# A change to a kernel

A Trainium2 kernel in Tile for eight cores. Each change is traced through the code before it is run; then its result is given, and at the end why.

## The inputs

From the reference program:

~~~python
D_MODEL = 1024
BATCH = 1
SEQ = 512
DEPTH = 1
N_FOURIER_GROUPS = 4
FOURIER_GROUP_DIM = 128
FOURIER_WIDTH = N_FOURIER_GROUPS * FOURIER_GROUP_DIM
DIL_PATTERNS = ((128, 1), (512, 4), (2048, 16))
N_DIL_GROUPS = 3
HEADS_PER_DIL_GROUP = 4
DIL_HEAD_DIM = 64
DIL_HEADS = N_DIL_GROUPS * HEADS_PER_DIL_GROUP
DIL_WIDTH = DIL_HEADS * DIL_HEAD_DIM
DIL_OUT_WIDTH = HEADS_PER_DIL_GROUP * DIL_HEAD_DIM
MEM_LEN = 256
MEM_HEADS = 4
MEM_HEAD_DIM = 128
MEM_WIDTH = MEM_HEADS * MEM_HEAD_DIM
N_BRANCHES = 3
COL_A_END = FOURIER_WIDTH
COL_B_END = COL_A_END + 3 * DIL_WIDTH
COL_C_END = COL_B_END + MEM_WIDTH
COL_TOTAL = COL_C_END + N_BRANCHES * D_MODEL
REL_BUCKETS = 32
REL_MAX_DIST = 1024
PEER_HEADS = 8
PEER_KEYS = 128
PEER_EXPERTS = PEER_KEYS * PEER_KEYS
PEER_QUERY_DIM = 128
PEER_HALF = PEER_QUERY_DIM // 2
PEER_TOPK = 16
PEER_CHUNK = 128
ALPHA = (2.0 * DEPTH) ** 0.25
BETA = (8.0 * DEPTH) ** -0.25
LN_EPS = 1e-5
NEG_INF = -1e30
_drawn_inputs = setup_float32
def setup_float32(seed: int = 0) -> dict:
    key = jax.random.key(0)
    ks = jax.random.split(key, 24)
    f32 = jnp.float32
    def nrm(k, shape, scale):
        return jax.random.normal(k, shape, f32) * scale
    return {
        "x": nrm(ks[0], (BATCH, SEQ, D_MODEL), 1.0),
        "mem": nrm(ks[1], (BATCH, MEM_LEN, D_MODEL), 1.0),
        "rel_bias": nrm(ks[2], (REL_BUCKETS, DIL_HEADS), 0.5),
        "ln0_g": 1.0 + nrm(ks[3], (D_MODEL,), 0.02),
        "ln0_b": nrm(ks[4], (D_MODEL,), 0.02),
        "w_in": nrm(ks[5], (DEPTH, D_MODEL, COL_TOTAL), D_MODEL ** -0.5),
        "b_in": nrm(ks[6], (DEPTH, COL_TOTAL), 0.02),
        "w_a": nrm(ks[7], (DEPTH, FOURIER_WIDTH, D_MODEL), FOURIER_WIDTH ** -0.5),
        "w_b": nrm(ks[8], (DEPTH, DIL_OUT_WIDTH, D_MODEL), DIL_OUT_WIDTH ** -0.5),
        "w_c": nrm(ks[9], (DEPTH, MEM_WIDTH, D_MODEL), MEM_WIDTH ** -0.5),
        "w_mem_kv": nrm(ks[10], (DEPTH, D_MODEL, 2 * MEM_WIDTH), D_MODEL ** -0.5),
        "w_o": nrm(ks[11], (DEPTH, D_MODEL, D_MODEL), BETA * D_MODEL ** -0.5),
        "ln1_g": 1.0 + nrm(ks[12], (DEPTH, D_MODEL), 0.02),
        "ln1_b": nrm(ks[13], (DEPTH, D_MODEL), 0.02),
        "w_pq": nrm(ks[14], (DEPTH, D_MODEL, PEER_HEADS * PEER_QUERY_DIM), D_MODEL ** -0.5),
        "sub_keys1": nrm(ks[15], (DEPTH, PEER_KEYS, PEER_HALF), PEER_HALF ** -0.5),
        "sub_keys2": nrm(ks[16], (DEPTH, PEER_KEYS, PEER_HALF), PEER_HALF ** -0.5),
        "u_tab": nrm(ks[17], (DEPTH, PEER_EXPERTS, D_MODEL), D_MODEL ** -0.5),
        "v_tab": nrm(ks[18], (DEPTH, PEER_EXPERTS, D_MODEL), BETA),
        "ln2_g": 1.0 + nrm(ks[19], (DEPTH, D_MODEL), 0.02),
        "ln2_b": nrm(ks[20], (DEPTH, D_MODEL), 0.02),
    }
def setup_float32(seed=0):
    import zlib
    import numpy as np
    out = dict(_drawn_inputs(seed))
    spreads = {}
    factors = {'b_in': 3.191, 'ln2_g': 2.836, 'ln2_b': 2.949}
    for name, (base, spread) in spreads.items():
        noise = np.random.default_rng([zlib.crc32(name.encode()), seed]).standard_normal(out[name].shape)
        drawn = base * np.exp(spread * noise) if base else spread * noise
        out[name] = __import__('jax').numpy.asarray(drawn.astype(out[name].dtype))
    for name, factor in factors.items():
        out[name] = (out[name] * factor).astype(out[name].dtype)
    return out
def setup_inputs():
    return {k: jnp.asarray(v).astype(jnp.bfloat16) for k, v in setup_float32(0).items()}
~~~

## The kernel

This version passes the check below. Parts that the changes do not touch are left out, as marked.

~~~python
import math
import numpy as np
import ml_dtypes
import concourse.bass as bass
import concourse.tile as tile
from concourse import mybir, masks
BF = mybir.dt.bfloat16
F32 = mybir.dt.float32
U32 = mybir.dt.uint32
AF = mybir.ActivationFunctionType
ALU = mybir.AluOpType
AX = mybir.AxisListType
P = 128
ALPHA = 2.0 ** 0.25
EPS = 1e-5
GROUPS = [list(range(8))]
def input_shard_spec():
    ax = ("core_a", "core_b", "hbm")
    return {"u_tab": (None, ax, None), "v_tab": (None, ax, None)}
def _bucket(rel):
    half, max_exact = 16, 8
    ret = np.where(rel > 0, half, 0)
    n = np.abs(rel)
    nf = np.maximum(n, 1).astype(np.float32)
    large = max_exact + (
        np.log(nf / np.float32(max_exact)) / np.float32(math.log(1024 / max_exact)) * np.float32(half - max_exact)
    ).astype(np.int32)
    large = np.minimum(large, half - 1)
    return ret + np.where(n < max_exact, n, large)
def _onehot_table():
    t = np.zeros((33, 9, 256), np.float32)
    D = np.arange(256) - 127
# ... lines 33 to 49 left out
def _dft_seq():
    out = np.zeros((2, 128, 4, 2, 256), np.float64)
    pos = np.arange(512)
    tok = 4 * (pos % 128) + pos // 128
    for h in range(2):
        cols = tok[h * 256:(h + 1) * 256]
        for r in range(4):
            rows = tok[r * 128:(r + 1) * 128]
            ang = 2 * np.pi * ((rows[:, None] * cols[None, :]) % 512) / 512
            out[h, :, r, 0] = np.cos(ang) / math.sqrt(512)
            out[h, :, r, 1] = -np.sin(ang) / math.sqrt(512)
    return out.reshape(2, 128, 2048).astype(ml_dtypes.bfloat16)
def _const_bf():
    c = np.zeros((128, 640), np.float64)
    c[:, 0:128] = np.eye(128)
    c[:, 128:256] = np.arange(128)[None, :]
    a = np.arange(128)
    ang = 2 * np.pi * ((a[:, None] * a[None, :]) % 128) / 128
    c[:, 256:384] = np.cos(ang) / math.sqrt(128)
    c[:, 384:512] = np.sin(ang) / math.sqrt(128)
    c[:, 512:640] = np.eye(128)[::-1]
    return c.astype(ml_dtypes.bfloat16)
def kernel(tc, ins, outs):
    nc = tc.nc
    out = outs[0]
    PE, DVE, ACT, POOL, SP = nc.tensor, nc.vector, nc.scalar, nc.gpsimd, nc.sync
# ... lines 76 to 86 left out
    with es:
        per = es.enter_context(tc.sbuf_pool(name="per", bufs=1))
# ... lines 89 to 91 left out
        ps = es.enter_context(tc.psum_pool(name="ps", bufs=1))
        dram = es.enter_context(tc.tile_pool(name="dram", bufs=1, space=bass.MemoryType.DRAM))
        early_cm = tc.sbuf_pool(name="early", bufs=1)
        early = early_cm.__enter__()
        es.enter_context(tc.manual_schedule())
        def mm(shape=(P, 512), dt=F32, name="mm", bufs=4):
            return ps.tile(list(shape), dt, name=name, tag=name, bufs=bufs)
        def tpt():
            return mm([P, 1024], BF, "tp", 2)
        def a2a(outap, inap, **kw):
            with tc.collective(replica_groups=GROUPS, shared_outs=[outap], sems=1) as cc:
                (recv,) = cc.sems
                inc = cc.remote_dma_broadcast_einops(outap, inap, remote_sem=recv, **kw)
                cc.wait_inc(recv, inc, acquire=[outap])
        xr = x.rearrange("(i r) d -> r i d", r=4)
        xt = [early.tile([P, 1024], BF, name="xt%d" % r) for r in range(4)]
        for r in range(4):
            SP.dma_start(out=xt[r][:], in_=xr[r, :, :])
        cb = per.tile([P, 640], BF, name="cb")
        oht = early.tile([33, 9 * 256], BF, name="oht", tag="s1")
        ACT.dma_start(out=cb[:], in_=cbd[:, :])
        ACT.dma_start(out=oht[:], in_=ohd[:, :])
        ident = cb[:, 0:128]
# ... lines 115 to 117 left out
        rw = early.tile([32, P], BF, name="rw")
        rw2 = early.tile([32, P], BF, name="rw2")
        relb = early.tile([33, 3], BF, name="relb")
        mhalf = per.tile([P, 1], F32, name="mhalf")
        onesf = per.tile([P, P], F32, name="onesf")
        onesb = per.tile([P, P], BF, name="onesb")
        keys = per.tile([P, 2, P], BF, name="keys")
        POOL.memset(rw[:], 0.0)
        POOL.memset(relb[:], 1.0)
        POOL.memset(mhalf[:], -0.5)
        with nc.allow_non_contiguous_dma(reason="small bias columns"):
            POOL.dma_start(out=relb[0:32, :], in_=ins["rel_bias"][:, :].rearrange("b (g j) -> b g j", g=3)[:, :, bass.ds(u, 1)].rearrange("b g j -> b (g j)"))
        POOL.dma_start(out=rw[0:8, :], in_=ins["ln0_g"][:].rearrange("(k p) -> k p", p=P))
        POOL.dma_start(out=rw[8:16, :], in_=ins["ln0_b"][:].rearrange("(k p) -> k p", p=P))
        POOL.dma_start(out=rw[16:17, :], in_=b_in[0:512].rearrange("(g c) -> g c", g=4)[bass.ds(u, 1), :])
        POOL.dma_start(out=rw[17:18, :], in_=b_in[2816:3328].rearrange("(g c) -> g c", g=4)[bass.ds(u, 1), :])
        POOL.dma_start(out=rw[18:21, :], in_=b_in[3328:6400].rearrange("(s b c) -> s b c", b=3, s=8)[bass.ds(pid, 1), :, :].rearrange("s b c -> (s b) c"))
        POOL.dma_start(out=rw[21:30, 0:64], in_=b_in[512:2816].rearrange("(g j c) -> g j c", g=9, j=4)[:, bass.ds(u, 1), :].rearrange("g j c -> (g j) c"))
        memt = early.tile([P, 2, 1024], BF, name="memt")
        SP.dma_start(out=memt[:], in_=ins["mem"][0, :, :].rearrange("(m p) d -> p m d", p=P))
        wB = early.tile([P, 8, 9, 64], BF, name="wB")
        w_in_k = w_in.rearrange("(k p) c -> k p c", p=P)
        for k in range(8):
            src = w_in_k[k, :, 512:2816].rearrange("p (g j c) -> p g j c", g=9, j=4)[:, :, bass.ds(u, 1), :]
            SP.dma_start(out=wB[:, k, :, :], in_=src.rearrange("p g j c -> p g (j c)"))
        xo = early.tile([64, 1024], BF, name="xo")
        xs = x.rearrange("(a i r) d -> r a i d", a=2, r=4)
        SP.dma_start(out=xo[:], in_=xs[bass.ds(pid // 2, 1), bass.ds(pid % 2, 1), :, :].rearrange("r a i d -> (r a i) d"))
        wA = early.tile([P, 8, P], BF, name="wA")
        SP.dma_start(out=wA[:], in_=w_in[:, 0:512].rearrange("(k p) (g c) -> p k g c", p=P, g=4)[:, :, bass.ds(u, 1), :].rearrange("p k g c -> p k (g c)"))
        wC = early.tile([P, 8, P], BF, name="wC")
        SP.dma_start(out=wC[:], in_=w_in[:, 2816:3328].rearrange("(k p) (g c) -> p k g c", p=P, g=4)[:, :, bass.ds(u, 1), :].rearrange("p k g c -> p k (g c)"))
        wkv = early.tile([P, 8, 2, P], BF, name="wkv")
        wkv_src = ins["w_mem_kv"][0, :, :].rearrange("(k p) (s g c) -> p k s g c", p=P, s=2, g=4)
        for s in range(2):
            SP.dma_start(out=wkv[:, :, s, :], in_=wkv_src[:, :, s, bass.ds(u, 1), :].rearrange("p k g c -> p k (g c)"))
        def rstd(dst, ve, n=P):
            POOL.tensor_tensor(out=dst, in0=ve, in1=mhalf[0:n, :], op=ALU.pow)
        def bn(src, n, name):
            st = early.tile([P, 2, 6], F32, name=name + "st", bufs=3)
            for c in range(2):
                DVE.bn_stats(st[0:n, c, :], src[:, c * 512:(c + 1) * 512])
            mv = early.tile([P, 2], F32, name=name + "mv", bufs=3)
            DVE.bn_aggr(mv[0:n, :], st[0:n, :, :].rearrange("p a b -> p (a b)"))
            DVE.tensor_scalar_add(mv[0:n, 1:2], mv[0:n, 1:2], EPS)
            return mv
        acc = early.tile([P, 4], F32, name="acc")
        junk = early.tile([P, 1024], BF, name="junk")
        rsx = [early.tile([P, 1], F32, name="rsx%d" % r) for r in range(4)]
        bank = [mm([P, 1024], BF, "mm", 4) for _ in range(4)]
        btab = early.tile([18, P], BF, name="btab")
        def astats(j, r):
            ACT.activation(junk[:], xt[r][:], AF.Identity, accum_out=acc[:, 2 * j:2 * j + 1])
            ACT.activation(junk[:], xt[r][:], AF.Square, accum_out=acc[:, 2 * j + 1:2 * j + 2])
        def table():
            pb = mm([P, 1024], F32, "sc", 1)
            for c in range(18):
                g = 0 if c < 14 else (1 if c < 16 else 2)
                PE.matmul(pb[:, c:c + 1], oht[:, c * P:(c + 1) * P], relb[:, g:g + 1], start=True, stop=True)
            b18 = early.tile([P, 18], BF, name="b18")
            ACT.copy(b18[:], pb[:, 0:18])
            tp = tpt()
            PE.transpose(tp[0:18, 0:P], b18[:], ident)
            ACT.copy(btab[:], tp[0:18, 0:P])
        def norm(r, mean):
            if mean is not None:
                DVE.tensor_scalar(xt[r][:], xt[r][:], mean, rsx[r][:], ALU.subtract, ALU.mult)
            for k in range(8):
                PE.transpose(bank[k // 2][:, (k % 2) * 512 + r * P:(k % 2) * 512 + (r + 1) * P], xt[r][:, k * P:(k + 1) * P], ident)
        mean13 = {}
        def mstats(j, r):
            mean13[r] = early.tile([P, 1], F32, name="mean%d" % r)
            DVE.tensor_scalar_mul(mean13[r][:], acc[:, 2 * j:2 * j + 1], 1.0 / 1024.0)
            msq = early.tile([P, 1], F32, name="msq%d" % r)
            DVE.tensor_scalar(msq[:], mean13[r][:], mean13[r][:], EPS, ALU.mult, ALU.subtract)
            vv = early.tile([P, 1], F32, name="vv%d" % r)
            DVE.scalar_tensor_tensor(out=vv[:], in0=acc[:, 2 * j + 1:2 * j + 2], scalar=1.0 / 1024.0, in1=msq[:], op0=ALU.mult, op1=ALU.subtract)
            rstd(rsx[r][:], vv[:])
        mv0 = bn(xt[0], P, "l0")
        rstd(rsx[0][:], mv0[:, 1:2])
        astats(0, 1)
        table()
        mv2 = bn(xt[2], P, "l0")
        rstd(rsx[2][:], mv2[:, 1:2])
        norm(0, mv0[:, 0:1])
        mstats(0, 1)
        norm(2, mv2[:, 0:1])
        nb1 = early.tile([P, 1], F32, name="nb1")
        DVE.scalar_tensor_tensor(out=nb1[:], in0=mean13[1][:], scalar=-1.0, in1=rsx[1][:], op0=ALU.mult, op1=ALU.mult)
        ACT.activation(xt[1][:], xt[1][:], AF.Identity, bias=nb1[:], scale=rsx[1][:])
        mv3 = bn(xt[3], P, "l0")
        rstd(rsx[3][:], mv3[:, 1:2])
        norm(1, None)
        memT = early.tile([P, 8, 256], BF, name="memT", tag="s1")
        mtp = []
        for k2 in range(2):
            tp = tpt()
            for kk in range(4):
                for m in range(2):
                    k = k2 * 4 + kk
                    PE.transpose(tp[:, kk * 256 + m * P:kk * 256 + (m + 1) * P], memt[:, m, k * P:(k + 1) * P], ident)
            mtp.append(tp)
        pt = mm([P, 2048], BF, "sc", 1)
        PE.transpose(pt[:, 0:32], rw[:, :], ident[0:32, 0:32])
        norm(3, mv3[:, 0:1])
        cols = per.tile([P, 32], F32, name="cols")
        ACT.copy(cols[:], pt[:, 0:32])
        h0T = early.tile([P, 8, 512], BF, name="h0T")
        for k in range(8):
            src = bank[k // 2][:, (k % 2) * 512:(k % 2 + 1) * 512]
            if k // 2 % 2 == 0:
                ACT.activation(h0T[:, k, :], src, AF.Identity, bias=cols[:, 8 + k:9 + k], scale=cols[:, k:k + 1])
            else:
                DVE.tensor_scalar(h0T[:, k, :], src, cols[:, k:k + 1], cols[:, 8 + k:9 + k], ALU.mult, ALU.add)
        hQ = early.tile([P, 8, 256], BF, name="hQ")
        DVE.tensor_copy(out=hQ[:], in_=h0T[:].rearrange("p k (h c) -> p k h c", h=2)[:, :, bass.ds(half, 1), :].rearrange("p k h c -> p k (h c)"))
        bAf, bCf = cols[:, 16:17], cols[:, 17:18]
        bBf = cols[:, 21:30]
        bscr = dram.tile([18, P], BF, name="bscr")
        SP.dma_start(out=bscr[:, :], in_=btab[:])
        dft = early.tile([P, 4, 2, 256], BF, name="dft")
        SP.dma_start(out=dft[:].rearrange("p r s c -> p (r s c)"), in_=dftd[bass.ds(half, 1), :, :].rearrange("o p f -> p (o f)"))
        flat = bscr[:, :].rearrange("a b -> (a b)")
        B0 = early.tile([P, 2, 4, P], BF, name="B0")
        B12 = early.tile([P, 2, P], BF, name="B12")
        def hankel(start, m):
            v = flat[bass.ds(start, m * 256)].rearrange("(t c) -> t c", c=256)[:, 0:P]
            v = v.unsqueeze(0).to_broadcast([P, m, P])
            pairs = [list(e) for e in v.ap]
            pairs[0] = [1, P]
            return bass.AP(v.tensor, v.offset, pairs)
        for l in range(2):
            SP.dma_start(out=B0[:, l, :, :], in_=hankel((3 - l - 2 * half) * 256, 4))
        SP.dma_start(out=B12[:], in_=hankel(7 * 256, 2))
        bV = early.tile([P, 3, 64], BF, name="bV")
        SP.dma_start(out=bV[:], in_=b_in[2048:2816].rearrange("(g j c) -> g j c", g=3, j=4)[:, bass.ds(u, 1), :].rearrange("g j c -> g (j c)").partition_broadcast(P))
        wG = early.tile([P, 8, 384], BF, name="wG")
# ... lines 255 to 259 left out
        wa = mid.tile([P, 4, 1024], BF, name="wa")
        wc = mid.tile([P, 4, 1024], BF, name="wc")
        wb = mid.tile([P, 2, 1024], BF, name="wb")
# ... lines 263 to 266 left out
        SP.dma_start(out=keys[:, 0, 0:64], in_=ins["sub_keys1"][0, :, :])
        SP.dma_start(out=keys[:, 1, 64:128], in_=ins["sub_keys2"][0, :, :])
        for i in range(3):
            uraws[i] = per.tile([P, 1024], BF, name="uraw", bufs=6)
            SP.dma_start(out=uraws[i][:], in_=ur[i, :, :])
        wo = mid.tile([P, 8, 1024], BF, name="wo")
        def wload(ks):
            for k in ks:
                SP.dma_start(out=wo[:, k, :], in_=ins["w_o"][0, k * P:(k + 1) * P, :])
        bGh = early.tile([P, 3], F32, name="bGh")
# ... lines 277 to 282 left out
        osend = early.tile([P, 8, 3, 64], BF, name="osend")
        POOL.memset(osend[:], 0.0)
        POOL.tensor_scalar_mul(bGh[:], cols[:, 18:21], 0.5)
        identf = per.tile([P, P], F32, name="identf")
        DVE.tensor_copy(out=identf[:], in_=ident)
        mvo = bn(xo, 64, "lo")
        rso = early.tile([P, 1], F32, name="rso")
        rstd(rso[0:64, :], mvo[0:64, 1:2], 64)
        xor = early.tile([64, 1024], F32, name="xor")
        DVE.tensor_scalar(xor[:], xo[:], mvo[0:64, 0:1], rso[0:64, :], ALU.subtract, ALU.mult)
        xresT = per.tile([P, 8, 64], F32, name="xresT")
        ga0 = early.tile([P, 16], F32, name="ga0")
        DVE.tensor_scalar_mul(ga0[:], cols[:, 0:16], ALPHA)
        def residual():
            pxo = mm()
            for k in range(8):
                PE.transpose(pxo[:, k * 64:(k + 1) * 64], xor[:, k * P:(k + 1) * P], identf[0:64, 0:64])
            DVE.tensor_tensor(out=xresT[:], in0=pxo[:].rearrange("p (k t) -> p k t", k=8), in1=ga0[:, 0:8].unsqueeze(2).to_broadcast([P, 8, 64]), op=ALU.mult)
            DVE.tensor_tensor(out=xresT[:], in0=xresT[:], in1=ga0[:, 8:16].unsqueeze(2).to_broadcast([P, 8, 64]), op=ALU.add)
        def proj(lhs, rhs, n_out, n):
            pz = mm()
            for k in range(8):
                PE.matmul(pz[0:n_out, 0:n], lhs(k), rhs(k), start=(k == 0), stop=(k == 7))
            return pz
        full = lambda k: h0T[:, k, :]
        own = lambda k: hQ[:, k, :]
        wBf = wB[:].rearrange("p k g c -> p k (g c)")
        k0T = early.tile([64, 512], BF, name="k0T")
        zAT = early.tile([P, 512], BF, name="zAT")
        pz = mm([P, 1024], F32, "sc", 1)
        for k in range(8):
            PE.matmul(pz[0:64, 0:512], wBf[:, k, 192:256], h0T[:, k, :], start=(k == 0), stop=(k == 7))
            PE.matmul(pz[:, 512:1024], wA[:, k, :], h0T[:, k, :], start=(k == 0), stop=(k == 7))
        ACT.activation(k0T[:], pz[0:64, 0:512], AF.Identity, bias=bBf[0:64, 3:4])
        ACT.activation(zAT[:], pz[:, 512:1024], AF.Identity, bias=bAf)
        qT = early.tile([64, 3, 256], BF, name="qT")
        pz = proj(lambda k: wBf[:, k, 0:64], own, 64, 256)
        DVE.tensor_scalar(qT[:, 0, :], pz[0:64, 0:256], bBf[0:64, 0:1], 0.125, ALU.add, ALU.mult)
        pz = proj(lambda k: wBf[:, k, 64:192], own, 128, 256)
        DVE.tensor_scalar(qT[:, 1, :], pz[0:64, 0:256], bBf[0:64, 1:2], 0.125, ALU.add, ALU.mult)
        DVE.tensor_scalar(qT[:, 2, :], pz[64:128, 0:256], bBf[0:64, 2:3], 0.125, ALU.add, ALU.mult)
        kT = early.tile([64, 2, 256], BF, name="kT")
        pz = proj(lambda k: wBf[:, k, 256:384], own, 128, 256)
        ACT.activation(kT[:, 0, :], pz[0:64, 0:256], AF.Identity, bias=bBf[0:64, 4:5])
        ACT.activation(kT[:, 1, :], pz[64:128, 0:256], AF.Identity, bias=bBf[0:64, 5:6])
        def scoreB(l):
            sc = mm([P, 1024], F32, "sc", 1)
            cl = slice(l * P, (l + 1) * P)
            PE.matmul(sc[:, 0:512], anti, B0[:, l, :, :].rearrange("p m c -> p (m c)"), start=True, stop=False)
            PE.matmul(sc[:, 512:768], anti, B12[:].rearrange("p g c -> p (g c)"), start=True, stop=False)
            PE.matmul(sc[:, 0:512], qT[:, 0, cl], k0T[:, :], start=False, stop=True)
            for g in range(2):
                PE.matmul(sc[:, 512 + g * P:640 + g * P], qT[:, 1 + g, cl], kT[:, g, cl], start=False, stop=(g == 1))
            nm = early.tile([P, 1], F32, name="nm", bufs=2)
            DVE.tensor_reduce(out=nm[:], in_=sc[:, 0:768], axis=AX.X, op=ALU.max, negate=True)
            pe = early.tile([P, 768], BF, name="pe", bufs=2)
            den = early.tile([P, 1], F32, name="den", bufs=2)
            ACT.activation(pe[:], sc[:, 0:768], AF.Exp, bias=nm[:], accum_out=den[:])
            return pe, den
        def normB(pe, den):
            rd = early.tile([P, 1], F32, name="rd", bufs=2)
            DVE.reciprocal(rd[:], den[:])
            DVE.tensor_scalar_mul(pe[:], pe[:], rd[:])
            return pe
        cscale = 128.0 ** -0.5
        def scoreC():
            scc = mm()
            for l in range(2):
                PE.matmul(scc[:, l * 256:(l + 1) * 256], qcT[:, l * P:(l + 1) * P], KcT[:, :], start=True, stop=True)
            nms = early.tile([P, 2], F32, name="nms")
            DVE.tensor_reduce(out=nms[:], in_=scc[:].rearrange("p (l m) -> p l m", l=2), axis=AX.X, op=ALU.max, negate=True)
            DVE.tensor_scalar_mul(nms[:], nms[:], cscale)
            pe = early.tile([P, 2, 256], BF, name="pec")
            den = early.tile([P, 2], F32, name="denc")
            for l in range(2):
                ACT.activation(pe[:, l, :], scc[:, l * 256:(l + 1) * 256], AF.Exp, bias=nms[:, l:l + 1], scale=cscale, accum_out=den[:, l:l + 1])
            return pe, den
        def normC(pe, den):
            rd = early.tile([P, 2], F32, name="rdc")
            DVE.reciprocal(rd[:], den[:])
            for l in range(2):
                DVE.tensor_scalar_mul(pe[:, l, :], pe[:, l, :], rd[:, l:l + 1])
        V0 = early.tile([P, 4, 64], BF, name="V0")
        V12 = early.tile([P, 2, 2, 64], BF, name="V12")
        Vc = early.tile([P, 2, P], BF, name="Vc")
        KcT = early.tile([P, 256], BF, name="KcT")
        qcT = early.tile([P, 256], BF, name="qcT")
        for k2 in range(2):
            ACT.copy(memT[:, k2 * 4:(k2 + 1) * 4, :].rearrange("p k c -> p (k c)"), mtp[k2][:])
        eB0 = scoreB(0)
        peB = [normB(*eB0)]
        pk = proj(lambda k: wkv[:, k, 0, :], lambda k: memT[:, k, :], 128, 256)
        ACT.copy(KcT[:], pk[:, 0:256])
        pz = proj(lambda k: wC[:, k, :], own, 128, 256)
        ACT.activation(qcT[:], pz[:, 0:256], AF.Identity, bias=bCf)
        pv = mm()
        for r in range(4):
            for k in range(8):
                PE.matmul(pv[:, r * 64:(r + 1) * 64], h0T[:, k, r * P:(r + 1) * P], wBf[:, k, 384:448], start=(k == 0), stop=(k == 7))
        DVE.tensor_tensor(out=V0[:], in0=pv[:, 0:256].rearrange("p (r c) -> p r c", r=4), in1=bV[:, 0:1, :].to_broadcast([P, 4, 64]), op=ALU.add)
        peC, denC = scoreC()
        eB1 = scoreB(1)
        normC(peC, denC)
        pv = mm()
        for l in range(2):
            for k in range(8):
                PE.matmul(pv[:, l * P:(l + 1) * P], hQ[:, k, l * P:(l + 1) * P], wBf[:, k, 448:576], start=(k == 0), stop=(k == 7))
        DVE.tensor_tensor(out=V12[:], in0=pv[:, 0:256].rearrange("p (l g c) -> p l g c", l=2, g=2), in1=bV[:, 1:3, :].unsqueeze(1).to_broadcast([P, 2, 2, 64]), op=ALU.add)
        pk = mm()
        for m in range(2):
            for k in range(8):
                PE.matmul(pk[:, m * P:(m + 1) * P], memT[:, k, m * P:(m + 1) * P], wkv[:, k, 1, :], start=(k == 0), stop=(k == 7))
        ACT.copy(Vc[:].rearrange("p m c -> p (m c)"), pk[:, 0:256])
        gsend = early.tile([P, 8, 3, 64], BF, name="gsend")
        def gate(b):
            pz = proj(lambda k: wG[:, k, b * P:(b + 1) * P], full, 128, 512)
            gt = early.tile([P, 512], BF, name="gt", bufs=2)
            ACT.activation(gt[:], pz[:], AF.Tanh, bias=bGh[:, b:b + 1], scale=0.5)
            DVE.tensor_scalar(gsend[:, :, b, :], gt[:].rearrange("p (s t) -> p s t", s=8), 0.5, 0.5, ALU.mult, ALU.add)
        PQ = early.tile([P, 4, 256], BF, name="PQ")
        def pvB(l):
            tp = tpt()
            for m in range(6):
                PE.transpose(tp[:, m * P:(m + 1) * P], peB[l][:, m * P:(m + 1) * P], ident)
            pT = early.tile([P, 6, P], BF, name="pT", bufs=2)
            DVE.tensor_copy(out=pT[:].rearrange("p m c -> p (m c)"), in_=tp[:, 0:768])
            return pT
        def pvB2(l, pT):
            po = mm()
            for m in range(6):
                vv = V0[:, m, :] if m < 4 else V12[:, l, m - 4, :]
                PE.matmul(po[0:64, 0:P], vv, pT[:, m, :], start=(m == 0), stop=(m == 5))
            for hh in range(2):
                DVE.tensor_copy(out=osend[0:64, hh * 4 + l * 2:hh * 4 + l * 2 + 2, 2, :], in_=po[0:64, 0:P].rearrange("p (a t) -> p a t", a=2))
        def pvC(l):
            tp = tpt()
            for m in range(2):
                PE.transpose(tp[:, m * P:(m + 1) * P], peC[:, l, m * P:(m + 1) * P], ident)
            pT = early.tile([P, 2, P], BF, name="pTc", bufs=2)
            ACT.copy(pT[:].rearrange("p m c -> p (m c)"), tp[:, 0:256])
            return pT
        def pvC2(l, pT):
            po = mm()
            for m in range(2):
                PE.matmul(po[:, 0:P], Vc[:, m, :], pT[:, m, :], start=(m == 0), stop=(m == 1))
            for hh in range(2):
                ACT.copy(osend[:, hh * 4 + l * 2:hh * 4 + l * 2 + 2, 1, :], po[:, 0:P].rearrange("p (a t) -> p a t", a=2))
# ... lines 430 to 450 left out
        orecv = per.tile([P, 8, 192], BF, name="orecv")
        grecv = per.tile([P, 24, 64], BF, name="grecv")
        a2a(orecv[:], osend[:].rearrange("p s b t -> p s (b t)"), rearrange="R p S f -> S p R f")
        gate(0)
        residual()
        gate(1)
        gate(2)
        osel = per.tile([P, 4, 2, 64], BF, name="osel")
        oselb = per.tile([P, 2, 64], BF, name="oselb")
        ov = orecv[:].rearrange("p (h u) f -> p h u f", h=2)
        DVE.tensor_copy(out=osel[:].rearrange("p u b t -> p u (b t)"), in_=ov[:, bass.ds(half, 1), :, 0:128].rearrange("p h u f -> p (h u) f"))
        ovb = orecv[0:64, :, 128:192].rearrange("p (h u e) f -> p h u e f", h=2, e=2)
        for e in range(2):
            DVE.tensor_copy(out=oselb[e * 64:(e + 1) * 64, :, :], in_=ovb[:, bass.ds(half, 1), :, e, :].rearrange("p h u f -> p (h u) f"))
        a2a(grecv[:].rearrange("p (s b) t -> p s (b t)", s=8), gsend[:].rearrange("p s b t -> p s (b t)"), rearrange="R p S f -> S p R f")
        ACT.copy(wo[0:1, 6, 0:1], cb[0:1, 0:1])
        wload(range(6, 8))
        for i in range(3, 6):
            uraws[i] = per.tile([P, 1024], BF, name="uraw", bufs=6)
            SP.dma_start(out=uraws[i][:], in_=ur[i, :, :])
        wpq = mid.tile([P, 8, 1024], BF, name="wpq")
        for k in range(8):
            SP.dma_start(out=wpq[:, k, :], in_=ins["w_pq"][0, k * P:(k + 1) * P, :])
        dsq = per.tile([1, 1], F32, name="dsq")
        ACT.activation(dsq[:], cb[0:1, 0:1], AF.Sqrt)
        UT = big.tile([P, 16, 8, P], BF, name="UT")
        def utrans(i):
            tp = tpt()
            for k in range(8):
                PE.transpose(tp[:, k * P:(k + 1) * P], uraws[i][:, k * P:(k + 1) * P], ident)
            if i in (1, 4):
                DVE.tensor_copy(out=UT[:, i, :, :].rearrange("p k c -> p (k c)"), in_=tp[:])
            else:
                ACT.copy(UT[:, i, :, :].rearrange("p k c -> p (k c)"), tp[:])
        early_cm.__exit__(None, None, None)
        late = es.enter_context(tc.sbuf_pool(name="late", bufs=1, reuse_waits="tile"))
        msum = []
        for b, w in enumerate((wa, wc, wb)):
            nu = 4 if b < 2 else 2
            py = mm()
            for dt in range(8):
                for uu in range(nu):
# ... lines 493 to 495 left out
            yb = late.tile([P, 8, 64], BF, name="yb%d" % b, tag="g2", bufs=8)
            ACT.copy(yb[:].rearrange("p k t -> p (k t)"), py[:])
            DVE.tensor_tensor(out=yb[:], in0=yb[:], in1=gb, op=ALU.mult)
            msum.append(yb)
            if b == 1:
                DVE.tensor_tensor(out=msum[0][:], in0=msum[0][:], in1=msum[1][:], op=ALU.add)
        mT = late.tile([P, 8, 64], BF, name="mT")
        DVE.tensor_tensor(out=mT[:], in0=msum[0][:], in1=msum[2][:], op=ALU.add)
        tp = tpt()
        KBD = per.tile([P, 256], BF, name="KBD")
        for s in range(2):
            PE.transpose(tp[:, s * P:(s + 1) * P], keys[:, s, :], ident)
        PE.transpose(tp[:, 256:288], rw2[:, :], ident[0:32, 0:32])
        DVE.tensor_copy(out=KBD[:], in_=tp[:, 0:256])
        c2 = per.tile([P, 32], F32, name="c2")
        DVE.tensor_copy(out=c2[:], in_=tp[:, 256:288])
        for i in range(3):
            utrans(i)
        pmo = mm()
        for k in range(8):
            for ko in range(8):
                PE.matmul(pmo[:, ko * 64:(ko + 1) * 64], wo[:, k, ko * P:(ko + 1) * P], mT[:, k, :], start=(k == 0 and ko == 0), stop=(k == 7 and ko == 7))
        def uload(i, gate=False):
            uraws[i] = per.tile([P, 1024], BF, name="uraw", bufs=6)
            if gate:
                DVE.tensor_copy(out=uraws[i][0:1, 0:1], in_=hhl[0:1, 0, 0, 0:1])
            SP.dma_start(out=uraws[i][:], in_=ur[i, :, :])
        def bk(ap, n):
            return ap.unsqueeze(1).to_broadcast([P, 8, n])
        def bt(ap, n):
            return ap.unsqueeze(2).to_broadcast([P, 8, n])
        xs2 = late.tile([P, 2, 8, 64], F32, name="xs2", tag="k4")
        DVE.tensor_tensor(out=xs2[:, 0, :, :], in0=pmo[:].rearrange("p (k t) -> p k t", k=8), in1=xresT[:], op=ALU.add)
        xsb = late.tile([P, 8, 2, 64], BF, name="xsb", tag="g2", bufs=8)
        ACT.activation(xsb[:, :, 1, :], xs2[:, 0, :, :], AF.Square)
        DVE.tensor_copy(out=xsb[:, :, 0, :], in_=xs2[:, 0, :, :])
# ... lines 532 to 536 left out
        msq = late.tile([P, 64], F32, name="msq")
        ACT.activation(msq[:], mean, AF.Square)
        var = late.tile([P, 64], F32, name="var")
        DVE.scalar_tensor_tensor(out=var[:], in0=pst[:, 64:128], scalar=EPS, in1=msq[:], op0=ALU.add, op1=ALU.subtract)
        rs = late.tile([P, 64], F32, name="rs")
        ACT.activation(rs[:], var[:], AF.Sqrt)
        DVE.tensor_tensor(out=x1, in0=x1, in1=bk(mean, 64), op=ALU.subtract)
        DVE.reciprocal(rs[:], rs[:])
        DVE.tensor_tensor(out=x1, in0=x1, in1=bt(c2[:, 0:8], 64), op=ALU.mult)
        h1T = late.tile([P, 8, 64], F32, name="h1T", tag="g2", bufs=8)
        DVE.tensor_tensor(out=x1, in0=x1, in1=bk(rs[:], 64), op=ALU.mult)
        hhl = late.tile([P, 2, 8, 64], BF, name="hhl")
        DVE.tensor_tensor(out=hhl[:, 0, :, :], in0=x1, in1=bt(c2[:, 8:16], 64), op=ALU.add)
        DVE.tensor_tensor(out=h1T[:], in0=x1, in1=bt(c2[:, 8:16], 64), op=ALU.add)
        DVE.tensor_tensor(out=hhl[:, 1, :, :], in0=h1T[:], in1=hhl[:, 0, :, :], op=ALU.subtract)
        for i in range(3, 6):
            utrans(i)
        for i in range(6, 10):
            uload(i, i == 6)
        h1f = late.tile([P, 8, 512], BF, name="h1f")
        a2a(h1f[:], hhl[:, 0, :, :].rearrange("p k t -> p (k t)"), repeat="R p f -> S p R f")
        resf = late.tile([P, 8, 64], F32, name="resf", tag="g2", bufs=8)
        POOL.tensor_scalar_mul(resf[:], h1T[:], ALPHA)
        reshl = late.tile([P, 2, 8, 64], BF, name="reshl")
        POOL.tensor_copy(out=reshl[:, 0, :, :], in_=resf[:])
        POOL.tensor_tensor(out=reshl[:, 1, :, :], in0=resf[:], in1=reshl[:, 0, :, :], op=ALU.subtract)
        iota16 = late.tile([P, P, 16], BF, name="iota16", tag="k4")
        POOL.tensor_copy(out=iota16[:], in_=iota.unsqueeze(2).to_broadcast([P, P, 16]))
        iota64 = late.tile([P, 16, 64], BF, name="iota64")
# ... lines 566 to 571 left out
        qhi = late.tile([P, 512], BF, name="qhi")
        ACT.copy(qhi[:], pq[:])
        qlo = late.tile([P, 512], BF, name="qlo")
        DVE.tensor_tensor(out=qlo[:], in0=pq[:], in1=qhi[:], op=ALU.subtract)
        acts = [late.tile([P, 8, 8, 64], BF, name="act%d" % z) for z in range(2)]
        act = lambda i: acts[i // 8][:, i % 8, :, :].rearrange("p r t -> p (r t)")
        h1v = h1f[:].rearrange("p r (k t) -> p r k t", k=8)
        def ux(i):
            pu = mm()
            for k in range(8):
                PE.matmul(pu[:].rearrange("p (r t) -> p r t", r=8), UT[:, i, k, :], h1v[:, :, k, :], start=(k == 0), stop=(k == 7))
            ACT.activation(act(i), pu[:], AF.Gelu)
        def uxt(i):
            ux(i)
            if i + 6 < 16:
                utrans(i + 6)
            if i + 12 < 16:
                uload(i + 12)
# ... lines 590 to 593 left out
        for hh in range(4):
# ... lines 595 to 600 left out
            sct = late.tile([P, 256], F32, name="sct%d" % hh)
# ... lines 602 to 605 left out
        Vt = late.tile([P, 16, 1024], BF, name="Vt")
        vr = ins["v_tab"][0, :, :].rearrange("(i j) d -> j i d", j=P)
        def vload(i):
            SP.dma_start(out=Vt[:, i, :], in_=vr[:, i, :])
# ... lines 610 to 618 left out
        vals = late.tile([P, 4, 2, 16], F32, name="vals")
        idx = late.tile([P, 4, 2, 16], U32, name="idx")
        def top16(rows, wname, w):
            wks = [late.tile([P, w], F32, name=wname, bufs=2) for _ in rows]
            for (v, ix, sv) in rows:
                DVE.max(out=v[:, 0:8], in_=sv)
            for (v, ix, sv), wk in zip(rows, wks):
                DVE.match_replace(out=wk[:], in_to_replace=v[:, 0:8], in_values=sv, imm_value=-3e38)
            for (v, ix, sv), wk in zip(rows, wks):
                DVE.max_index(out=ix[:, 0:8], in_max=v[:, 0:8], in_values=sv)
            for (v, ix, sv), wk in zip(rows, wks):
                DVE.max(out=v[:, 8:16], in_=wk[:])
            for (v, ix, sv), wk in zip(rows, wks):
                DVE.max_index(out=ix[:, 8:16], in_max=v[:, 8:16], in_values=wk[:])
        for hh in range(4):
            top16([(vals[:, hh, s, :], idx[:, hh, s, :], scs[hh][:, s * P:(s + 1) * P]) for s in range(2)], "wk", P)
        idf = late.tile([P, 2, 16, 4], BF, name="idf")
        DVE.tensor_copy(out=idf[:], in_=idx[:].rearrange("p h s a -> p s a h"))
        cand = late2.tile([P, 4, 80], F32, name="cand")
        for (p0, a0, na, nb) in ((0, 0, 2, 16), (32, 2, 2, 8), (48, 4, 4, 4), (64, 8, 8, 2)):
            DVE.tensor_tensor(out=cand[:, :, p0:p0 + na * nb].rearrange("p h (a b) -> p h a b", a=na), in0=vals[:, :, 0, a0:a0 + na].unsqueeze(3).to_broadcast([P, 4, na, nb]), in1=vals[:, :, 1, 0:nb].unsqueeze(2).to_broadcast([P, 4, na, nb]), op=ALU.add)
        top = late.tile([P, 4, 16], F32, name="top")
        ic = late.tile([P, 4, 16], U32, name="ic")
        for hp in range(2):
            top16([(top[:, hh, :], ic[:, hh, :], cand[:, hh, :]) for hh in (2 * hp, 2 * hp + 1)], "wk2", 80)
        lists = late.tile([P, 3, 64], BF, name="lists")
        ex = late.tile([P, 4, 16], F32, name="ex")
# ... lines 646 to 650 left out
        dec = late2.tile([P, 4, 64], U32, name="dec")
        ab = late2.tile([P, 2, 64], U32, name="ab")
        DVE.tensor_single_scalar(dec[:, 0, :], icf, 4, ALU.logical_shift_right)
        DVE.tensor_scalar(dec[:, 1, :], icf, 15, 16, ALU.bitwise_and, ALU.bitwise_or)
        DVE.tensor_tensor(out=dec[:, 2, :], in0=dec[:, 1, :], in1=dec[:, 0, :], op=ALU.logical_shift_left)
        DVE.tensor_single_scalar(ab[:, 0, :], dec[:, 2, :], 5, ALU.logical_shift_right)
        DVE.tensor_single_scalar(dec[:, 3, :], dec[:, 2, :], 31, ALU.bitwise_and)
        DVE.tensor_tensor(out=dec[:, 1, :], in0=dec[:, 3, :], in1=dec[:, 0, :], op=ALU.logical_shift_right)
        DVE.tensor_single_scalar(ab[:, 1, :], dec[:, 1, :], 15, ALU.bitwise_and)
        abf = late.tile([P, 2, 16, 4], BF, name="abf")
        DVE.tensor_copy(out=abf[:], in_=ab[:].rearrange("p s (h k) -> p s k h", h=4))
        ohl = [late.tile([P, 16, 64], BF, name="oh", tag="g2", bufs=8) for _ in range(2)]
# ... lines 663 to 672 left out
        sm = late.tile([P, 4], F32, name="sm")
        DVE.reduce_sum(out=sm[:], in_=ex[:], axis=AX.X)
        DVE.reciprocal(sm[:], sm[:])
        DVE.tensor_tensor(out=lists[:, 2, :].rearrange("p (k h) -> p h k", h=4), in0=ex[:], in1=sm[:].unsqueeze(2).to_broadcast([P, 4, 16]), op=ALU.mult)
        lT = late.tile([P, 3, 64], BF, name="lT")
        tp = tpt()
# ... lines 679 to 682 left out
        DVE.tensor_copy(out=lT[:].rearrange("p f t -> p (f t)"), in_=tp[:, 0:192])
        grs = [late2.tile([P, 8, 16, 16], BF, name="gr%d" % q) for q in range(4)]
        ohs = {}
        def onehots(q):
            ts = slice(q * 16, (q + 1) * 16)
            ohB = late2.tile([P, P, 16], BF, name="ohB", bufs=2)
            DVE.tensor_tensor(out=ohB[:], in0=iota16[:], in1=lT[:, 1, ts].unsqueeze(1).to_broadcast([P, P, 16]), op=ALU.is_equal)
            ohA = late2.tile([P, P, 16], BF, name="ohA", bufs=2)
            DVE.tensor_tensor(out=ohA[:], in0=iota16[:], in1=lT[:, 0, ts].unsqueeze(1).to_broadcast([P, P, 16]), op=ALU.is_equal)
            DVE.tensor_tensor(out=ohA[:], in0=ohA[:], in1=lT[:, 2, ts].unsqueeze(1).to_broadcast([P, P, 16]), op=ALU.mult)
            ohs[q] = (ohB, ohA)
        def gmat(q):
            ohB, ohA = ohs[q]
            gs = late2.tile([P, 8, 16, 16], BF, name="gs", bufs=2)
            for t4 in range(4):
                gp = mm()
                for tt in range(4):
                    t = t4 * 4 + tt
                    PE.matmul(gp[:, tt * P:(tt + 1) * P], ohB[:, :, t], ohA[:, :, t], start=True, stop=True)
                o = gs[:].rearrange("p s i t -> p t (s i)")[:, t4 * 4:(t4 + 1) * 4, :]
                ACT.copy(o, gp[:].rearrange("p (t e) -> p t e", t=4))
            a2a(grs[q][:].rearrange("p r i t -> p r (i t)"), gs[:].rearrange("p r i t -> p r (i t)"), rearrange="R p S f -> S p R f")
        gas = {}
        def gamul(q, z):
            if z == 0:
                gas[q] = [late2.tile([P, 8, 8, 16], BF, name="ga%d" % y, bufs=2) for y in range(2)]
            DVE.tensor_tensor(out=gas[q][z][:], in0=acts[z][:, :, :, q * 16:(q + 1) * 16], in1=grs[q][:].rearrange("p r i t -> p i r t")[:, z * 8:(z + 1) * 8], op=ALU.mult)
# ... lines 710 to 728 left out
        def vpart(q, d0):
            py = mm()
            for d in range(2):
                for i in range(16):
                    PE.matmul(py[:, d * P:(d + 1) * P], Vt[:, i, (d0 + d) * P:(d0 + d + 1) * P], gas[q][i // 8][:, i % 8, :, :].rearrange("p r t -> p (r t)"), start=(i == 0), stop=(i == 15))
            if d0 == 0:
                yss[q] = late.tile([P, 8, 8, 16], BF, name="ys", tag="g2", bufs=8)
            o = yss[q][:, :, d0:d0 + 2, :].rearrange("p s d t -> p d s t")
            v = py[:, 0:256].rearrange("p (d s t) -> p d s t", d=2, s=8)
            (ACT.copy if d0 % 4 == 0 else DVE.tensor_copy)(o, v)
        def ysend(q):
            yrs[q] = late.tile([P, 8, 128], BF, name="yr", tag="g2", bufs=8)
            a2a(yrs[q][:], yss[q][:].rearrange("p s d t -> p s (d t)"), rearrange="R p S f -> S p R f")
        reds = {}
        def reduce1(q):
            pr = mm([P, 1024], F32, "sc", 1)
            acc = pr[:, 0:128]
            for j in range(2):
                PE.matmul(acc.rearrange("p (d t) -> p d t", d=8), ident, reshl[:, j, :, q * 16:(q + 1) * 16], start=(j == 0), stop=False)
            for r in range(8):
                PE.matmul(acc, ident, yrs[q][:, r, :], start=False, stop=(r == 7))
            x2b = late.tile([P, 8, 2, 16], BF, name="x2b", bufs=2)
            ACT.activation(x2b[:, :, 1, :], acc.rearrange("p (d t) -> p d t", d=8), AF.Square)
            DVE.tensor_copy(out=x2b[:, :, 0, :], in_=acc.rearrange("p (d t) -> p d t", d=8))
            reds[q] = (pr, x2b)
        def reduce2(q):
# ... lines 755 to 758 left out
            msq = late.tile([P, 16], F32, name="msq2", bufs=2)
            ACT.activation(msq[:], st[:, 0:16], AF.Square)
            var = late.tile([P, 16], F32, name="var2", bufs=2)
            DVE.scalar_tensor_tensor(out=var[:], in0=st[:, 16:32], scalar=EPS, in1=msq[:], op0=ALU.add, op1=ALU.subtract)
            rs = late.tile([P, 16], F32, name="rs2", bufs=2)
            ACT.activation(rs[:], var[:], AF.Sqrt)
            x2c = late.tile([P, 8, 16], F32, name="x2c", bufs=2)
# ... lines 766 to 770 left out
            o2 = late.tile([P, 8, 16], BF, name="o2", bufs=2)
            DVE.tensor_tensor(out=o2[:], in0=x2c[:], in1=bt(c2[:, 24:32], 16), op=ALU.add)
            o2s[q] = o2
        def ogather(q):
            orow = late.tile([16, 1024], BF, name="orow", tag="g2", bufs=8)
            for z in range(2):
                tp = tpt()
                for d in range(4):
                    PE.transpose(tp[0:16, d * P:(d + 1) * P], o2s[q][:, z * 4 + d, :], ident)
                (ACT.copy if z else DVE.tensor_copy)(orow[:, z * 512:(z + 1) * 512], tp[0:16, 0:512])
            oalls[q] = late.tile([P, 1024], BF, name="oall", tag="g2", bufs=8)
            a2a(oalls[q][:], orow[:], repeat="R t f -> S (R t) f")
        dst = out[0, :, :].rearrange("(a i r) d -> r a i d", a=2, r=4)
        def outp(q):
            for r in range(4):
                (SP if r % 2 == 0 or q < 3 else ACT).dma_start(out=dst[r, :, q * 16:(q + 1) * 16, :], in_=oalls[q][r * 32:(r + 1) * 32, :])
# ... lines 787 to 807 left out
~~~

## The check

Each version is built for the chip and then run in the instruction-level simulator with its race detector on. The run must end, and the outputs must be finite and agree with the reference within bounds. A version can fail by a data race, a semaphore race, a deadlock, NaN or inf, wrong values, a read of memory that it has not written, or a refusal by the build. The simulator fills memory that was never written with NaN and refuses most reads of bytes that still belong to an earlier tile. Tile gives a tile its slot at its first write; tiles of one tag take their slots in the order in which the code first writes them, while other ready work may be reordered; a deadlock over slots is found when the kernel is built.

## Change 1, to the kernel above

~~~diff
--- before.py
+++ after.py
@@ -133,8 +133,6 @@
         POOL.dma_start(out=rw[17:18, :], in_=b_in[2816:3328].rearrange("(g c) -> g c", g=4)[bass.ds(u, 1), :])
         POOL.dma_start(out=rw[18:21, :], in_=b_in[3328:6400].rearrange("(s b c) -> s b c", b=3, s=8)[bass.ds(pid, 1), :, :].rearrange("s b c -> (s b) c"))
         POOL.dma_start(out=rw[21:30, 0:64], in_=b_in[512:2816].rearrange("(g j c) -> g j c", g=9, j=4)[:, bass.ds(u, 1), :].rearrange("g j c -> (g j) c"))
-        memt = early.tile([P, 2, 1024], BF, name="memt")
-        SP.dma_start(out=memt[:], in_=ins["mem"][0, :, :].rearrange("(m p) d -> p m d", p=P))
         wB = early.tile([P, 8, 9, 64], BF, name="wB")
         w_in_k = w_in.rearrange("(k p) c -> k p c", p=P)
         for k in range(8):
@@ -147,6 +145,8 @@
         SP.dma_start(out=wA[:], in_=w_in[:, 0:512].rearrange("(k p) (g c) -> p k g c", p=P, g=4)[:, :, bass.ds(u, 1), :].rearrange("p k g c -> p k (g c)"))
         wC = early.tile([P, 8, P], BF, name="wC")
         SP.dma_start(out=wC[:], in_=w_in[:, 2816:3328].rearrange("(k p) (g c) -> p k g c", p=P, g=4)[:, :, bass.ds(u, 1), :].rearrange("p k g c -> p k (g c)"))
+        memt = early.tile([P, 2, 1024], BF, name="memt")
+        SP.dma_start(out=memt[:], in_=ins["mem"][0, :, :].rearrange("(m p) d -> p m d", p=P))
         wkv = early.tile([P, 8, 2, P], BF, name="wkv")
         wkv_src = ins["w_mem_kv"][0, :, :].rearrange("(k p) (s g c) -> p k s g c", p=P, s=2, g=4)
         for s in range(2):
@@ -196,30 +196,17 @@
         mv0 = bn(xt[0], P, "l0")
         rstd(rsx[0][:], mv0[:, 1:2])
         astats(0, 1)
-        table()
+        astats(1, 3)
         mv2 = bn(xt[2], P, "l0")
         rstd(rsx[2][:], mv2[:, 1:2])
         norm(0, mv0[:, 0:1])
         mstats(0, 1)
         norm(2, mv2[:, 0:1])
-        nb1 = early.tile([P, 1], F32, name="nb1")
-        DVE.scalar_tensor_tensor(out=nb1[:], in0=mean13[1][:], scalar=-1.0, in1=rsx[1][:], op0=ALU.mult, op1=ALU.mult)
-        ACT.activation(xt[1][:], xt[1][:], AF.Identity, bias=nb1[:], scale=rsx[1][:])
-        mv3 = bn(xt[3], P, "l0")
-        rstd(rsx[3][:], mv3[:, 1:2])
-        norm(1, None)
-        memT = early.tile([P, 8, 256], BF, name="memT", tag="s1")
-        mtp = []
-        for k2 in range(2):
-            tp = tpt()
-            for kk in range(4):
-                for m in range(2):
-                    k = k2 * 4 + kk
-                    PE.transpose(tp[:, kk * 256 + m * P:kk * 256 + (m + 1) * P], memt[:, m, k * P:(k + 1) * P], ident)
-            mtp.append(tp)
+        norm(1, mean13[1][:])
+        mstats(1, 3)
         pt = mm([P, 2048], BF, "sc", 1)
         PE.transpose(pt[:, 0:32], rw[:, :], ident[0:32, 0:32])
-        norm(3, mv3[:, 0:1])
+        norm(3, mean13[3][:])
         cols = per.tile([P, 32], F32, name="cols")
         ACT.copy(cols[:], pt[:, 0:32])
         h0T = early.tile([P, 8, 512], BF, name="h0T")
@@ -233,6 +220,7 @@
         DVE.tensor_copy(out=hQ[:], in_=h0T[:].rearrange("p k (h c) -> p k h c", h=2)[:, :, bass.ds(half, 1), :].rearrange("p k h c -> p k (h c)"))
         bAf, bCf = cols[:, 16:17], cols[:, 17:18]
         bBf = cols[:, 21:30]
+        table()
         bscr = dram.tile([18, P], BF, name="bscr")
         SP.dma_start(out=bscr[:, :], in_=btab[:])
         dft = early.tile([P, 4, 2, 256], BF, name="dft")
@@ -309,12 +297,14 @@
         wBf = wB[:].rearrange("p k g c -> p k (g c)")
         k0T = early.tile([64, 512], BF, name="k0T")
         zAT = early.tile([P, 512], BF, name="zAT")
+        V0 = early.tile([P, 4, 64], BF, name="V0")
         pz = mm([P, 1024], F32, "sc", 1)
         for k in range(8):
             PE.matmul(pz[0:64, 0:512], wBf[:, k, 192:256], h0T[:, k, :], start=(k == 0), stop=(k == 7))
-            PE.matmul(pz[:, 512:1024], wA[:, k, :], h0T[:, k, :], start=(k == 0), stop=(k == 7))
+            for r in range(4):
+                PE.matmul(pz[:, 512 + r * 64:576 + r * 64], h0T[:, k, r * P:(r + 1) * P], wBf[:, k, 384:448], start=(k == 0 and r == 0), stop=(k == 7 and r == 3))
         ACT.activation(k0T[:], pz[0:64, 0:512], AF.Identity, bias=bBf[0:64, 3:4])
-        ACT.activation(zAT[:], pz[:, 512:1024], AF.Identity, bias=bAf)
+        pzv = pz
         qT = early.tile([64, 3, 256], BF, name="qT")
         pz = proj(lambda k: wBf[:, k, 0:64], own, 64, 256)
         DVE.tensor_scalar(qT[:, 0, :], pz[0:64, 0:256], bBf[0:64, 0:1], 0.125, ALU.add, ALU.mult)
@@ -325,6 +315,9 @@
         pz = proj(lambda k: wBf[:, k, 256:384], own, 128, 256)
         ACT.activation(kT[:, 0, :], pz[0:64, 0:256], AF.Identity, bias=bBf[0:64, 4:5])
         ACT.activation(kT[:, 1, :], pz[64:128, 0:256], AF.Identity, bias=bBf[0:64, 5:6])
+        pz = proj(lambda k: wA[:, k, :], full, 128, 512)
+        ACT.activation(zAT[:], pz[:], AF.Identity, bias=bAf)
+        DVE.tensor_tensor(out=V0[:], in0=pzv[:, 512:768].rearrange("p (r c) -> p r c", r=4), in1=bV[:, 0:1, :].to_broadcast([P, 4, 64]), op=ALU.add)
         def scoreB(l):
             sc = mm([P, 1024], F32, "sc", 1)
             cl = slice(l * P, (l + 1) * P)
@@ -362,24 +355,24 @@
             DVE.reciprocal(rd[:], den[:])
             for l in range(2):
                 DVE.tensor_scalar_mul(pe[:, l, :], pe[:, l, :], rd[:, l:l + 1])
-        V0 = early.tile([P, 4, 64], BF, name="V0")
         V12 = early.tile([P, 2, 2, 64], BF, name="V12")
         Vc = early.tile([P, 2, P], BF, name="Vc")
         KcT = early.tile([P, 256], BF, name="KcT")
         qcT = early.tile([P, 256], BF, name="qcT")
+        memT = early.tile([P, 8, 256], BF, name="memT", tag="s1")
         for k2 in range(2):
-            ACT.copy(memT[:, k2 * 4:(k2 + 1) * 4, :].rearrange("p k c -> p (k c)"), mtp[k2][:])
+            tp = tpt()
+            for kk in range(4):
+                for m in range(2):
+                    k = k2 * 4 + kk
+                    PE.transpose(tp[:, kk * 256 + m * P:kk * 256 + (m + 1) * P], memt[:, m, k * P:(k + 1) * P], ident)
+            ACT.copy(memT[:, k2 * 4:(k2 + 1) * 4, :].rearrange("p k c -> p (k c)"), tp[:])
         eB0 = scoreB(0)
         peB = [normB(*eB0)]
         pk = proj(lambda k: wkv[:, k, 0, :], lambda k: memT[:, k, :], 128, 256)
         ACT.copy(KcT[:], pk[:, 0:256])
         pz = proj(lambda k: wC[:, k, :], own, 128, 256)
         ACT.activation(qcT[:], pz[:, 0:256], AF.Identity, bias=bCf)
-        pv = mm()
-        for r in range(4):
-            for k in range(8):
-                PE.matmul(pv[:, r * 64:(r + 1) * 64], h0T[:, k, r * P:(r + 1) * P], wBf[:, k, 384:448], start=(k == 0), stop=(k == 7))
-        DVE.tensor_tensor(out=V0[:], in0=pv[:, 0:256].rearrange("p (r c) -> p r c", r=4), in1=bV[:, 0:1, :].to_broadcast([P, 4, 64]), op=ALU.add)
         peC, denC = scoreC()
         eB1 = scoreB(1)
         normC(peC, denC)
@@ -454,7 +447,14 @@
         gate(0)
         residual()
         gate(1)
-        gate(2)
+        tp = tpt()
+        KBD = per.tile([P, 256], BF, name="KBD")
+        for s in range(2):
+            PE.transpose(tp[:, s * P:(s + 1) * P], keys[:, s, :], ident)
+        PE.transpose(tp[:, 256:288], rw2[:, :], ident[0:32, 0:32])
+        DVE.tensor_copy(out=KBD[:], in_=tp[:, 0:256])
+        c2 = per.tile([P, 32], F32, name="c2")
+        DVE.tensor_copy(out=c2[:], in_=tp[:, 256:288])
         osel = per.tile([P, 4, 2, 64], BF, name="osel")
         oselb = per.tile([P, 2, 64], BF, name="oselb")
         ov = orecv[:].rearrange("p (h u) f -> p h u f", h=2)
@@ -462,6 +462,7 @@
         ovb = orecv[0:64, :, 128:192].rearrange("p (h u e) f -> p h u e f", h=2, e=2)
         for e in range(2):
             DVE.tensor_copy(out=oselb[e * 64:(e + 1) * 64, :, :], in_=ovb[:, bass.ds(half, 1), :, e, :].rearrange("p h u f -> p (h u) f"))
+        gate(2)
         a2a(grecv[:].rearrange("p (s b) t -> p s (b t)", s=8), gsend[:].rearrange("p s b t -> p s (b t)"), rearrange="R p S f -> S p R f")
         ACT.copy(wo[0:1, 6, 0:1], cb[0:1, 0:1])
         wload(range(6, 8))
@@ -478,7 +479,7 @@
             tp = tpt()
             for k in range(8):
                 PE.transpose(tp[:, k * P:(k + 1) * P], uraws[i][:, k * P:(k + 1) * P], ident)
-            if i in (1, 4):
+            if i in (1, 3, 5):
                 DVE.tensor_copy(out=UT[:, i, :, :].rearrange("p k c -> p (k c)"), in_=tp[:])
             else:
                 ACT.copy(UT[:, i, :, :].rearrange("p k c -> p (k c)"), tp[:])
@@ -501,16 +502,8 @@
                 DVE.tensor_tensor(out=msum[0][:], in0=msum[0][:], in1=msum[1][:], op=ALU.add)
         mT = late.tile([P, 8, 64], BF, name="mT")
         DVE.tensor_tensor(out=mT[:], in0=msum[0][:], in1=msum[2][:], op=ALU.add)
-        tp = tpt()
-        KBD = per.tile([P, 256], BF, name="KBD")
-        for s in range(2):
-            PE.transpose(tp[:, s * P:(s + 1) * P], keys[:, s, :], ident)
-        PE.transpose(tp[:, 256:288], rw2[:, :], ident[0:32, 0:32])
-        DVE.tensor_copy(out=KBD[:], in_=tp[:, 0:256])
-        c2 = per.tile([P, 32], F32, name="c2")
-        DVE.tensor_copy(out=c2[:], in_=tp[:, 256:288])
-        for i in range(3):
-            utrans(i)
+        utrans(0)
+        utrans(1)
         pmo = mm()
         for k in range(8):
             for ko in range(8):
@@ -549,7 +542,7 @@
         DVE.tensor_tensor(out=hhl[:, 0, :, :], in0=x1, in1=bt(c2[:, 8:16], 64), op=ALU.add)
         DVE.tensor_tensor(out=h1T[:], in0=x1, in1=bt(c2[:, 8:16], 64), op=ALU.add)
         DVE.tensor_tensor(out=hhl[:, 1, :, :], in0=h1T[:], in1=hhl[:, 0, :, :], op=ALU.subtract)
-        for i in range(3, 6):
+        for i in range(2, 6):
             utrans(i)
         for i in range(6, 10):
             uload(i, i == 6)
~~~

### Trace

1. The diff in order.
 - `memt` and its SP load move behind `wC`.
 - `table()` leaves the statistics block; `astats(1, 3)` takes its place (`acc[:, 2:4]`, `junk`).
 - `nb1`, the ACT normalisation of `xt[1]`, `mv3` and the early `memT`/`mtp` block go. In come `norm(1, mean13[1][:])`, `mstats(1, 3)` and `norm(3, mean13[3][:])`.
 - `table()` is now called after `hQ`, just before `bscr` (tags "sc", "tp").
 - `V0` matmuls join the `k0T` loop in `pz[:, 512:768]`; `pzv` keeps that tile; `zAT` gets a `proj` (tag "mm"); the `V0` add follows it.
 - `memT` transposes sit directly before their copies (tags "tp", "s1"); the old `pv` block for `V0` goes.
 - `KBD`/`c2` move to after `gate(1)`; `gate(2)` moves behind `oselb`.
 - `utrans` copies 3 and 5 go to DVE and 4 to ACT; calls split as 0,1 and then 2..5.

2. Does the row 3 statistic give the same formula? `astats(1, 3)` writes the sum to `acc[:, 2:3]` and the squares to `acc[:, 3:4]`. `mstats(1, 3)` reads exactly columns 2 and 3. `msq` is mean·mean − EPS, and `vv` is sumsq/1024 − msq, that is var + EPS; POOL raises it to −0.5. `acc` has 4 columns, so both indices fit. Row 1 uses columns 0 and 1, and `norm(1, ...)` applies (x − mean)·rstd, the same value as the removed ACT form with bias −mean·rstd.

3. Who reads the removed names? `nb1` and `mv3` have no other printed reader, and `mtp` was read only by the two replaced copies. `mean13[3]`, `msq3` and `vv3` are written inside `mstats` before `norm(3, ...)`. ACT reads raw `xt[3]` in `astats` and DVE overwrites it later; both go through one tile, and the read-then-write dependency is on an access Tile tracks. The three new [P, 1] tiles are 4 bytes of payload per partition each, against one removed; growth is small.

4. Do the "sc" tiles (one slot) still follow each other? The new order is `pt`, `pb`, `pz`, then `sc` of `scoreB(0)` and `scoreB(1)`. `pt` is last read by `ACT.copy(cols[:], pt[:, 0:32])`, before `table()`. `pb` is last read by the `b18` copy, before `pz`. Neither of these holders needs a later tile of the tag in order to finish.

5. Could `pzv` block that single slot? Its readers are `k0T` (columns 0:512) and the `V0` add (512:768). The `V0` add stands before `def scoreB` and every call of it. Between lie four `proj` calls, all on "mm", whose four `bank` tiles were released by the `h0T` reads. The add also needs `bV`, whose SP load precedes it. The queue position of that load is after `bscr` and the Hankel loads, which need `btab`; `btab` needs `oht`, `relb` and the free "sc" slot. None of those needs `V0`. No cycle.

6. Is the interleaved accumulation right? `pz` is [P, 1024] F32, 4096 bytes: columns 0:512 are one 2 KiB bank, 512:1024 the next. At k=0, r=0 the matmul has start=True and writes 512:576 on 128 partitions. The Trainium skill (PSUM) says this clears the bits of the whole bank over the written quadrants, data untouched. At k=0, r=1 it writes 576:640 with start=False: bits are clear, so it overwrites; r=2 and r=3 likewise at 640 and 704. At k=4 all four add to set bits. At k=7, r=3 ends at 768 with stop. A second start, which would wipe the other groups' bits, does not occur in that bank. The `k0T` starts touch only the first bank. The `V0` read covers 512:768, exactly the columns written.
 Operands: `h0T[:, k, r*128:...]` gives 128 output rows and `wBf[:, k, 384:448]` gives 64 columns, as in the removed block. DVE has one PSUM input there, `bV` being SBUF.

7. Does tag "s1" overwrite `oht`? `memT` is first written by the ACT copy after `zAT`; the last `oht` read is the c=17 matmul in `table()`, now earlier than that. The order holds. Each k2 trip fills eight transposes, columns 0..1023 of a 2 KiB "tp" tile, then copies it out; two slots rotate. `memt` is loaded before in the code, so its transposes read written bytes. `KcT` and `Vc` read `memT` after both copies.

8. Are `bscr` and the bias still fed? `table()` writes `btab[:]` before the `bscr` DMA; the Hankel loads follow. `oht` and `relb` were loaded at the start, and `table()` needs nothing produced by SP after `bscr`.

9. Can `KBD` and `c2` run earlier? They read `keys`, `rw2` and `ident`. `keys[:, 0, 0:64]` and `keys[:, 1, 64:128]` are loaded well above. The writers of the zero halves and of `rw2` are left out. The only left-out span between the new and old sites, 493 to 495, lies in the branch-output loop; no printed line between writes either tile. The read also moves inside the life of `early`, which owns `rw2`. The tile is taken, read by DVE and released before any `utrans`. The same 640 bytes of `per` are taken earlier, with none added; no total can be formed.

10. Does `gate(2)` behind `osel` create a wait between cores? `orecv` depends on `osend` of all cores, complete before `gate(0)`. `gate(2)` fills `gsend[:, :, 2, :]`, and the `grecv` send comes after it, so all three slices are written. No core's first send depends on `gate(2)`.

11. Do the `uraw` slots (6) still turn? Tiles 0..5 fill them. `uload(6)` needs tile 0 released, by `utrans(0)` before `pmo`. `uload(7)` needs `utrans(1)`, `uload(8)` needs `utrans(2)`, `uload(9)` needs `utrans(3)`; the latter two run in the 2..5 loop directly above the loads. The gating DVE copy reads `hhl[0:1, 0, 0, 0:1]`, written already. UT[:, 0..5] are each written once before `ux`. For i≥6 the choice stays ACT.

12. Forecast: no printed line yields a fault. The riskiest access is the shared-bank `V0` accumulation together with the long-held `pzv`; it is closed by `start=(k == 0 and r == 0)` and by the `V0` add standing before `scoreB(0)`. A pass is expected, with the unseen writers of `rw2` and the unformed space total as the remaining doubt.

Verdict before the run: it passes the check (chance of passing: 88 in 100).

### Result

The version passed the check.

## Why change 1 passed

A near version deadlocked:

~~~text
concourse.bass_interp.DeadlockException: Deadlock detected!
Tile tp_846 (needed by I-848, InstMatmult from kernel.py::502) is waiting for a slot of tag 'tp' (without tag= or offset=, a tile's tag is its name) of pool 'ps' (bufs=2); all of that tag's slots are held by tp_826, tp_836.
If the tiles on a line above must be live at the same time, raise bufs= for their tag or give some of them another tag.
Core 0, ins I-727, BassTilePoolBoundary (release boundary of pool early) from kernel.py::478 deadlocked waiting for instruction I-850, InstMatmult from kernel.py::503 to complete in instruction I-727
[cut]
~~~

From that version to this one:

~~~diff
--- before.py
+++ after.py
@@ -448,4 +448,12 @@
         residual()
         gate(1)
+        tp = tpt()
+        KBD = per.tile([P, 256], BF, name="KBD")
+        for s in range(2):
+            PE.transpose(tp[:, s * P:(s + 1) * P], keys[:, s, :], ident)
+        PE.transpose(tp[:, 256:288], rw2[:, :], ident[0:32, 0:32])
+        DVE.tensor_copy(out=KBD[:], in_=tp[:, 0:256])
+        c2 = per.tile([P, 32], F32, name="c2")
+        DVE.tensor_copy(out=c2[:], in_=tp[:, 256:288])
         osel = per.tile([P, 4, 2, 64], BF, name="osel")
         oselb = per.tile([P, 2, 64], BF, name="oselb")
@@ -497,12 +505,4 @@
         utrans(0)
         utrans(1)
-        tp = tpt()
-        KBD = per.tile([P, 256], BF, name="KBD")
-        for s in range(2):
-            PE.transpose(tp[:, s * P:(s + 1) * P], keys[:, s, :], ident)
-        PE.transpose(tp[:, 256:288], rw2[:, :], ident[0:32, 0:32])
-        DVE.tensor_copy(out=KBD[:], in_=tp[:, 0:256])
-        c2 = per.tile([P, 32], F32, name="c2")
-        DVE.tensor_copy(out=c2[:], in_=tp[:, 256:288])
         pmo = mm()
         for k in range(8):
~~~

The easiest place to break is the slot order of tag "tp" around the release of `early`. `rw2` is an `early` tile, so the release waits for `PE.transpose(tp[:, 256:288], rw2[:, :], ...)`, which needs a "tp" slot. `tpt()` gives that tag 2 slots.

The near version issued this block after `utrans(0)` and `utrans(1)`. Its message matches: tp_846 waits while tp_826 and tp_836 (the tiles of those two calls, the two of the tag written directly before it) hold both slots. I-727, the release boundary of `early`, waits for I-850, the `rw2` transpose. The message is cut before the last link. Likely the copies into `UT` that would free the slots stand behind `ACT.copy(yb...)` and the DVE work on `yb`. `yb` is in `late`, opened after `early` closes, and the kernel enters `tc.manual_schedule()`.

The passing version puts the block after `gate(1)`, ahead of `early_cm.__exit__(None, None, None)`, so the transpose waits for nothing in `late`. In the earlier kernel the block also stood after the exit, but ahead of `for i in range(3): utrans(i)`, so a slot was free. The rule comes from the message: a tile waits while all its tag's slots are held, and a pool's release waits for its last accessors.

The trace in hindsight. Step 9 decided it, in part: it saw that `rw2` belongs to `early` and that the "tp" tile is "released before any `utrans`". It did not join these into the cycle of slot, copy and pool release. Step 12 ranked the `V0` accumulation as riskiest, while the near run points to the `rw2` transpose.

Recounted: `KBD` 512 bytes plus `c2` 128 is 640; the `rw2` transpose uses columns 256 to 287 of a 1024-column tile. Step 9 rested on unprinted writers of `rw2` and the zero halves of `keys`, step 10 on unprinted calls that fill `osend`. The pass settles those doubts and the space total for the simulator; a chip run is not run.

To carry over. When a block that reads a tile of a closing pool is moved, check whether its PSUM slot can be held by earlier work whose evacuation waits for that pool's release; here, place the block before those `utrans` calls or before the exit.
